# A change to a kernel

A Trainium2 kernel in raw Bass. Each change is traced through the code before it is run; then its result is given, and at the end why.

## The inputs

From the reference program:

~~~python
D_MODEL = 1024
BATCH = 1
SEQ = 2048
DEPTH = 1
DEC_BATCH = 8
DEC_SEQ = 4
PAST_LEN = 16384
PAGE_SIZE = 128
W_A = D_MODEL // 2
HGRN_EXPAND = 128
H_A = W_A // HGRN_EXPAND
DK = HGRN_EXPAND
DV = W_A // H_A
CHUNK = 32
W_B = D_MODEL // 2
POOL_WINDOWS = (2, 4, 8, 16)
N_POOL_GROUPS = len(POOL_WINDOWS)
G_B = W_B // N_POOL_GROUPS
POOL_BUF = max(POOL_WINDOWS) - 1
D_IN = 4 * W_A + 2 * W_B + 2 * D_MODEL
EPS = 1e-6
kernel_name = 'hgrn2_pool_gated_hybrid_step'
_drawn_inputs = setup_inputs
def setup_inputs(seed: int = 0) -> dict:
    key = jax.random.key(seed)
    ks = jax.random.split(key, 14)
    nrm = lambda k, s: jax.random.normal(k, s, jnp.float32)
    return {
        'x_prompt': nrm(ks[0], (BATCH, SEQ, D_MODEL)),
        'x_sample': nrm(ks[1], (DEC_BATCH, DEC_SEQ, D_MODEL)),
        'state_hgrn': 0.5 * nrm(ks[2], (DEPTH, DEC_BATCH, H_A, DK, DV)),
        'state_pool': nrm(ks[3], (DEPTH, DEC_BATCH, POOL_BUF, W_B)),
        'norm_g': 1.0 + 0.02 * nrm(ks[4], (DEPTH, D_MODEL)),
        'w_in': nrm(ks[5], (DEPTH, D_MODEL, D_IN)) * D_MODEL ** -0.5,
        'lb_logits': 0.1 * nrm(ks[6], (DEPTH + 1, W_A)),
        'hgrn_norm_g': 1.0 + 0.02 * nrm(ks[7], (DEPTH, DV)),
        'w_proj_a': nrm(ks[8], (DEPTH, W_A, D_MODEL)) * W_A ** -0.5,
        'w_pool': nrm(ks[9], (DEPTH, N_POOL_GROUPS, G_B, G_B)) * G_B ** -0.5,
        'pool_scale': 1.0 + 0.1 * nrm(ks[10], (DEPTH, W_B)),
        'w_proj_b': nrm(ks[11], (DEPTH, W_B, D_MODEL)) * W_B ** -0.5,
        'w_out': nrm(ks[12], (DEPTH, D_MODEL, D_MODEL)) * D_MODEL ** -0.5,
        'final_norm_g': 1.0 + 0.02 * nrm(ks[13], (D_MODEL,)),
    }
def setup_inputs(seed=0):
    import zlib
    import numpy as np
    out = dict(_drawn_inputs(seed))
    spreads = {}
    factors = {}
    for name, (base, spread) in spreads.items():
        noise = np.random.default_rng([zlib.crc32(name.encode()), seed]).standard_normal(out[name].shape)
        drawn = base * np.exp(spread * noise) if base else spread * noise
        out[name] = __import__('jax').numpy.asarray(drawn.astype(out[name].dtype))
    for name, factor in factors.items():
        out[name] = (out[name] * factor).astype(out[name].dtype)
    return out
~~~

## The kernel

This version passes the check below. Parts that the changes do not touch are left out, as marked.

~~~python
from contextlib import ExitStack
import numpy as np
import concourse.bass as bass
from concourse import mybir
F32 = mybir.dt.float32
F32R = mybir.dt.float32r
U32 = mybir.dt.uint32
ALU = mybir.AluOpType
ACT = mybir.ActivationFunctionType
P = 128
D = 1024
KD = D // P
SEQ = 2048
NB, NT = 8, 4
SAMPLE = NB * NT
T = 416
TILES = (SEQ + SAMPLE) // T
H = 4
G = 4
CHUNK = 32
NG = 3
PT = T - SAMPLE
BUF = 15
WINDOWS = (2, 4, 8, 16)
# ... lines 25 to 40 left out
SLOT = {u: s for s, u in enumerate(UNITS)}
# ... lines 42 to 45 left out
ACC = {a: n for n, a in enumerate(ACCS)}
# ... lines 47 to 61 left out
        if _s == 4 * _h + 9:
            B5_USES.append(("o", _h))
    if _s == XNORM:
        B4_USES.append(("xssq", 0))
B5_USES.append(("yssq", 0))
C_NG, C_GN, C_PS, C_FG, C_LB = 0, 8, 9, 13, 21
# ... lines 68 to 74 stand in the diff
KJ = 4
DQ, DG, DR0, DR1, DK, C_FAC = 0, 4, 5, 8, 10, 14
POOL_OUT = 3
RC_FIRST = G + 1
YNORM = 4
def step_kernel(nc, xT, w_all, consts, w_pool, s_in, buf_in, yT, sp_out, pp_out, ss_out, ps_out):
    with ExitStack() as ctx:
        start = (int(nc.sbuf_base) + 63) // 64 * 64
        top = [start]
        def put(name, shape, dt=F32, at=None, parts=P):
            size = 4 * int(np.prod(shape))
            if at is None:
                at = top[0]
                top[0] += (size + 31) // 32 * 32
            return nc.alloc_sbuf_tensor_at(name, [parts, *shape], dt, offset=at)
        def region(size):
            at = top[0]
            top[0] += (size + 31) // 32 * 32
            return at
        B = 4 * T
        BS = (B + 255) // 256 * 256
# ... lines 96 to 101 left out
        h_at = region(2 * KD * BS)
        hhi = [put(f"hhi{k}", [T], F32R, h_at + k * BS) for k in range(KD)]
        hlo = [put(f"hlo{k}", [T], F32R, h_at + (KD + k) * BS) for k in range(KD)]
        pads = [h_at + k * BS + B for k in range(2 * KD)]
        def pad(name, shape):
            assert 4 * int(np.prod(shape)) <= BS - B
            return put(name, shape, F32, pads.pop())
        y_at = region(2 * KD * BS)
# ... lines 110 to 112 left out
        r1 = region(16 * B)
        mhi = [put(f"mhi{k}", [T], F32R, r1 + k * B) for k in range(KD)]
        mlo = [put(f"mlo{k}", [T], F32R, r1 + (KD + k) * B) for k in range(KD)]
        r2 = region(KD * B)
        xin = put("xin", [KD, T], F32, r2)
        own = region(2 * B)
        hg = [r1 + i * B for i in range(16)] + [r2 + i * B for i in range(8)] + [own, own + B]
        names = ["b", "d", "dl", "e1", "e2", "e4", "e30", "e31", "q20", "q21", "ga0", "ga1", "ga2", "os",
                 "osq", "rst", "og0", "og1", "sf0", "sf1", "qf0", "qf1", "kin0", "kin1", "vt", "logf"]
        buf = {n: put("h_" + n, [T], F32, at) for n, at in zip(names, hg)}
# ... lines 123 to 127 left out
        q2 = [buf["q20"], buf["q21"]]
# ... lines 129 to 132 left out
        r3 = region(10 * B + 128)
        gA = [put(f"gA{i}", [T], F32, r3 + a * B) for i, a in enumerate((0, 2, 4))]
        gB = [put(f"gB{i}", [T], F32, r3 + a * B) for i, a in enumerate((1, 3, 5))]
        mA = [put(f"mA{i}", [T], F32, r3 + (6 + i) * B) for i in range(2)]
        mB = [put(f"mB{i}", [T], F32, r3 + (8 + i) * B) for i in range(2)]
        s_all = put("s_all", [4, P], F32, r3)
        h0 = [put(f"h0_{k}", [T], F32, r3 + k * B) for k in range(KD)]
        bg_own = region(B)
        bg = [put("bg0", [T], F32, bg_own), put("bg1", [T], F32, r3 + 4 * B), put("bg2", [T], F32, r3 + 5 * B)]
        pa = put("pa", [BUF + T], F32, r3 + 6 * B)
        pb = put("pb", [BUF + T], F32, r3 + 6 * B + 1728)
        pooled = [put(f"pooled{i}", [T], F32, r3 + 6 * B + 3456 + i * B) for i in range(2)]
        h32 = [put(f"h32_{i}", [T], F32, r3 + (4 + i) * B) for i in range(2)]
        ysq = [put(f"ysq{i}", [T], F32, r3 + i * B) for i in range(2)]
        yacc = put("yacc", [T], F32, r3 + 6 * B)
        yrs = put("yrs", [T], F32, r3 + 8 * B)
        xsq_at = region(2 * B)
        xsq = [put(f"xsq{i}", [T], F32, xsq_at + i * B) for i in range(2)]
        xacc_at = region(B)
        xacc = put("xacc", [T], F32, xacc_at)
        sqh_at = region(B)
        sqh = put("sqh", [T], F32R, sqh_at)
        sql = {n: put(f"sql_{n}", [T], F32R, at) for n, at in (("head", hg[names.index("osq")]), ("x", xacc_at),
                                                               ("y", r3 + 6 * B))}
        xrs = xsq[0]
        xr_at = region(KD * B)
# ... lines 159 to 168 stand in the diff
        qr0 = put("qr0", [NG, 3, CHUNK])
        qr1 = put("qr1", [NG, 2, CHUNK])
        kj4 = put("kj4", [NG, 4, CHUNK])
        q4 = [put(f"q4_{i}", [NG, 4, CHUNK]) for i in range(2)]
        wph, wplo = put("wph", [G, P], F32R, kj_at), put("wplo", [G, P], F32R, kj_at + 4 * G * P)
        assert kj_at + 8 * G * P <= top[0]
        pooled_hi = [put(f"pooled_hi{i}", [T], F32R, hg[names.index(n)]) for i, n in enumerate(("e1", "e2"))]
        pooled_lo = [put(f"pooled_lo{i}", [T], F32R, hg[names.index(n)]) for i, n in enumerate(("e4", "e30"))]
# ... lines 177 to 180 left out
        ats = pad("ats", [SAMPLE])
# ... lines 182 to 184 left out
        exts_size = 4 * G * NB * (BUF + NT)
        pas_size = 4 * NB * (BUF + NT)
        exts = put("exts", [G, NB, BUF + NT], F32, xsq_at)
        pas = put("pas", [NB, BUF + NT], F32, xsq_at + exts_size)
        pbs = put("pbs", [NB, BUF + NT], F32, xsq_at + exts_size + pas_size)
        assert exts_size + 2 * pas_size <= 3 * B
        wpl = put("wpl", [G, P])
        cst = pad("cst", [C_N])
        smask = put("smask", [T])
        smask_s = pad("smask_s", [SAMPLE])
# ... lines 195 to 200 stand in the diff
        lb = pad("lb", [8, H])
        eps_t = pad("eps_t", [1])
        rc = put("rc", [G, BUF])
        ptmp = pad("ptmp", [BUF])
        assert top[0] <= nc.sbuf_usable_end, (top[0], nc.sbuf_usable_end)
        lb0, oml, noml = lb[:, 0], lb[:, 1], lb[:, 2]
        Z = [ctx.enter_context(nc.psum_tensor(f"Z{i}", [P, 512], F32)) for i in range(NZ)]
        B4, B5, B6, B7 = [ctx.enter_context(nc.psum_tensor(f"B{i}", [P, 512], F32)) for i in range(4, 8)]
        def sem(name):
            return ctx.enter_context(nc.semaphore(name))
        w_landed = [sem(f"w_landed{i}") for i in range(RAW)]
        w0_landed = [sem(f"w0_landed{i}") for i in range(EARLY - RAW)]
        x0_landed = [sem(f"x0_landed{i}") for i in range(4)]
        xin_landed, xres_landed, cst_landed = sem("xin_landed"), sem("xres_landed"), sem("cst_landed")
        wpl_landed = sem("wpl_landed")
        s0_landed, buf_landed = [sem(f"s0_landed{i}") for i in range(2)], sem("buf_landed")
        y_stored, snew_stored, ends_stored = sem("y_stored"), sem("snew_stored"), sem("ends_stored")
        acc_done, tv_done, tk_done, sc_done = sem("acc_done"), sem("tv_done"), sem("tk_done"), sem("sc_done")
        p_done, o_done, ssq_done, mix_done = sem("p_done"), sem("o_done"), sem("ssq_done"), sem("mix_done")
        xssq_done, yssq_done = sem("xssq_done"), sem("yssq_done")
        whi_made, sq_made, sg_made, sb_made = sem("whi_made"), sem("sq_made"), sem("sg_made"), sem("sb_made")
        logf_made, exp_made, osq_made, rst_made = sem("logf_made"), sem("exp_made"), sem("osq_made"), sem("rst_made")
        xsq_made, xrs_made, hhi_made = sem("xsq_made"), sem("xrs_made"), sem("hhi_made")
        yhi_made, mhi_made, ysq_made, yrs_made = sem("yhi_made"), sem("mhi_made"), sem("ysq_made"), sem("yrs_made")
        lbe_made = sem("lbe_made")
        wlo_made, kin_made, b_made, d_made = sem("wlo_made"), sem("kin_made"), sem("b_made"), sem("d_made")
        q_made, s_made, s0_copied, og_made = sem("q_made"), sem("s_made"), sem("s0_copied"), sem("og_made")
        t1_made, ylo_made, rc_used, pooled_made = sem("t1_made"), sem("ylo_made"), sem("rc_used"), sem("pooled_made")
        hist_kept, ybm_made, mlo_made = sem("hist_kept"), sem("ybm_made"), sem("mlo_made")
        h32_made, hlo_made, y_made, vms_made = sem("h32_made"), sem("hlo_made"), sem("y_made"), sem("vms_made")
        lb_made, zeroed, ptmp_made = sem("lb_made"), sem("zeroed"), sem("ptmp_made")
        wph_made, wplo_made, pmh_made, pml_made = sem("wph_made"), sem("wplo_made"), sem("pmh_made"), sem("pml_made")
        x0_summed, gained, scaled = sem("x0_summed"), sem("gained"), sem("scaled")
        kj_made, dq_made, ktm_made, vtm_made = sem("kj_made"), sem("dq_made"), sem("ktm_made"), sem("vtm_made")
        ssplit, xsplit, ysplit = sem("ssplit"), sem("xsplit"), sem("ysplit")
# ... lines 236 to 241 stand in the diff
        def first(t):
            return isinstance(t, int) and t == 0
        def rows(g, j):
            r = 3 - j if g == 1 else j
            return slice(r * CHUNK, (r + 1) * CHUNK)
        def nth(t, per, i):
            return t * per + (i + 1)
# ... lines 249 to 269 left out
        def s_value(t, last, h, i):
            return t * 4 * H + h * (NG + NB if last else 4) + i + 1
        def p_value(t, last, h, i):
            return t * H + h * (3 if last else 1) + i + 1
        def win_value(t, last, g, level, sample=False):
# ... lines 275 to 280 left out
        def _(sp):
# ... lines 282 to 294 left out
            def tile(t, last):
                for s in range(NU):
# ... lines 297 to 305 left out
                    if s == 6 and last:
                        sp.wait_ge(ysplit, t)
                        sp.dma_start(s0[0][:], s_in[0]).then_inc(s0_landed[0], 16)
                        sp.wait_ge(h32_made, (TILES - 1) * KD)
                        sp.dma_start(exts[:, :, :, 0:BUF], buf_in).then_inc(buf_landed, 16)
                    if s == 14 and last:
                        sp.wait_ge(y_stored, 16 * (TILES - 1))
                        sp.dma_start(s0[1][:], s_in[1]).then_inc(s0_landed[1], 16)
                    if last and s in (15, 19, 23, 27):
                        h = (s - 15) // 4
                        sp.wait_ge(s_made, s_value(t, last, h, NG + NB - 1))
                        sp.dma_start(ss_out[h], snew[min(h, 1)][:]).then_inc(snew_stored, 16)
                        if h < 2:
                            sp.wait_ge(o_done, nth(t, H, h))
                            sp.dma_start(s0[h][:], s_in[h + 2]).then_inc(s0_landed[h], 16)
# ... lines 321 to 326 left out
                if last:
                    sp.dma_start(sp_out, carry[:]).then_inc(ends_stored, 16)
                    sp.wait_ge(ybm_made, nth(t, G, G - 1))
                    sp.dma_start(pp_out, ext[:, :, PT:PT + BUF]).then_inc(ends_stored, 16)
                    sp.dma_start(ps_out, exts[:, :, :, NT:NT + BUF]).then_inc(ends_stored, 16)
                    parts = [(POOL_OUT, POOL_OUT + 2), (0, 2), (POOL_OUT + 2, KD - 1), (KD - 1, KD), (2, POOL_OUT)]
                    for lo, hi in parts:
                        if hi <= POOL_OUT:
                            sp.wait_ge(y_made_pool, hi)
                        else:
                            sp.wait_ge(y_made, t * KD + hi - POOL_OUT)
                        sp.dma_start(yT[t, :, lo:hi, :], xres[:, lo:hi, :]).then_inc(y_stored, 16)
# ... lines 339 to 349 left out
        def _(pe):
# ... lines 351 to 355 left out
            def small(t, last, s):
                for h in range(H):
                    base = 4 * h
                    if s == base + 12:
# ... lines 360 to 362 left out
                    if s == base + 6:
# ... lines 364 to 366 left out
                        elif last:
                            pe.wait_ge(s_made, s_value(t, last, h - 1, NG + NB - 1))
                        else:
                            pe.wait_ge(s_made, s_value(t, last, h - 1, 3))
                        transposes(B6, vt, tv_done, vt)
                    if s == base + 7:
# ... lines 373 to 377 left out
                        else:
                            pe.wait_ge(ktm_made, nth(t, H, h - 1))
                        transposes(B7, kj4[:].rearrange("p g j n -> p (g j n)"), tk_done, e4)
# ... lines 381 to 383 left out
                        for g in range(NG):
                            after = [qr0[:, g].rearrange("p j n -> p (j n)"), qr1[:, g].rearrange("p j n -> p (j n)"),
                                     q2[h % 2][:, g * P + 3 * CHUNK:(g + 1) * P]]
                            for j in range(3):
                                at = g * P + j * CHUNK
                                pe.matmul(B4[rows(g, j), at + CHUNK:(g + 1) * P], e4[:, at:at + CHUNK],
                                          after[j], start=True, stop=True)
                            for j in (3, 0, 1, 2):
                                c = slice(g * P + j * CHUNK, g * P + (j + 1) * CHUNK)
# ... lines 393 to 401 stand in the diff
                            mm = pe.matmul(B6[:, 3 * P:4 * P], ktm[:, 3, :], vtm[:, 3, :], start=True, stop=True)
                        mm.then_inc(p_done, 1)
                        if last:
                            pe.wait_ge(vms_made, 2 * h + 1)
                            sample_products(B7, vms[0])
                    if s == base + 9:
                        outputs(t, last, h)
                    if s == base + 9 and last:
                        pe.wait_ge(s_made, s_value(t, last, h, NG - 1))
                        pe.wait_ge(vms_made, 2 * h + 2)
                        sample_products(B6, vms[1])
                if s in MIX_SLOT:
# ... lines 414 to 416 left out
                    if g == 1:
                        pe.wait_ge(ktm_made, nth(t, H, H - 1))
                    if g < 2:
                        pe.wait_ge(s_made, s_value(t, last, H - 1, NG + NB - 1 if last else 3))
                    else:
                        pe.wait_ge(ybm_made, nth(t, G, g - 2))
                    three((B6, B7)[g % 2][:, 0:T], (wph[:, g, :], wplo[:, g, :]),
# ... lines 424 to 426 left out
                    pe.wait_ge(xsplit, t + 1)
                    sum_squares(B4, "x").then_inc(xssq_done, 1)
                if s == YNORM and not first(t):
                    y_squares(t - 1, False)
            def transposes(bank, src, done, rest):
                for g in range(NG):
# ... lines 433 to 439 stand in the diff
                mm = sum_squares(B5, "y", not last)
                if last:
                    pe.wait_ge(ysq_made, nth(t, KD, KD - 1))
                    mm = pe.matmul(B5[:, 0:T], ones_r[:].bitcast(F32), ysq[(KD - 1) % 2][:], start=False, stop=True)
                mm.then_inc(yssq_done, 1)
            def sum_squares(bank, what, final=True):
                pe.matmul(bank[:, 0:T], ones_r[:], sqh[:], start=True, stop=False)
                return pe.matmul(bank[:, 0:T], ones_r[:], sql[what][:], start=False, stop=final)
            def outputs(t, last, h):
                pe.wait_ge(b4_read, b4_done(t, "scores", h))
                pe.wait_ge(b5_read, b5_done(t, "o", h) - 1)
                for g in range(3):
                    c = slice(g * P, (g + 1) * P)
                    pe.matmul(B5[:, c], vtm[:, g, :], at_sb[:, c], start=(g == 0), stop=False,
                              skip_group_check=True)
                a3 = ats[:] if last else at_sb[:, PT:T]
                pe.matmul(B5[:, PT:T], vtm[:, 3, :], a3, start=False, stop=False,
                          skip_group_check=True)
                pe.wait_ge(s_made, s_value(t, last, h, NG - 1))
                pe.wait_ge(s0_copied, nth(t, H, h))
                pe.wait_ge(q_made, nth(t, 3 * H, 3 * h + 2))
                for g in range(NG):
                    pe.matmul(B5[:, g * P:(g + 1) * P], s_all[:, g, :],
                              q4[h % 2][:, g].rearrange("p j n -> p (j n)"), start=False, stop=False,
                              skip_group_check=True)
                if not last:
# ... lines 466 to 476 stand in the diff
                out = Z[ACC[acc] % NZ][:, 0:T]
                for i, (k, hi, lo, ready, value) in enumerate(blocks):
                    if ready is not None:
                        pe.wait_ge(ready, value)
                    mm = part(s, out, k, hi, lo, i == 0, i == len(blocks) - 1)
                mm.then_inc(acc_done, 1)
# ... lines 483 to 485 left out
            def part(s, out, k, hi, lo, first, final):
                c = slice(k * P, (k + 1) * P)
                return three(out, (whi[s % RING][:, c], wlo[s % RING][:, c]), (hi[:], lo[:]), first, final)
            def tile(t, last):
                for s, (kind, i) in enumerate(UNITS):
                    if first(t) and s == 6:
                        pe.wait_ge(masks, MASKS)
# ... lines 493 to 538 left out
            def late_low(u):
# ... lines 540 to 548 left out
                for k in range(KD):
                    mm = pe.matmul(out, wlo[u][:, k * P:(k + 1) * P], hhi[k][:], start=False, stop=(k == KD - 1))
                mm.then_inc(acc_done, 1)
# ... lines 552 to 555 left out
            def x_squares():
                for i in range(2):
                    pe.wait_ge(x0_summed, KD - 3 + i)
                    mm = pe.matmul(B4[:, 0:T], ones_r[:].bitcast(F32), h0[i][:], start=(i == 0), stop=(i == 1))
                mm.then_inc(xssq_done, 1)
            pe.wait_ge(zeroed, ZEROED)
            for _ in range(WARM):
                pe.matmul(B5[:, 0:PT], ones_r[:].bitcast(F32), at_sb[:, 0:PT], start=True, stop=True)
# ... lines 564 to 568 left out
        def _(act):
            def split(t, n):
                raw_landed(act, t, n)
                act.activation(whi[n % RING][:], raw(t, n)[:], ACT.Copy).then_inc(whi_made, 1)
# ... lines 573 to 579 left out
            def x_norm(value, out):
                act.wait_ge(xssq_done, value)
                act.activation(out[:], B4[:, 0:T], ACT.Ln, bias=eps_t[:], scale=1.0 / D).then_inc(b4_read, 1)
            def x_norm_exp(value, b4_value, out):
                act.wait_ge(b4_read, b4_value)
                act.activation(out[:], out[:], ACT.Exp, scale=-0.5).then_inc(xrs_made, 1)
            def h_hi(value, k):
                act.wait_ge(h32_made, (value - 2) * KD + k + 1)
                act.activation(hhi[k][:], h32[k % 2][:], ACT.Copy).then_inc(hhi_made, 1)
# ... lines 589 to 610 left out
            def tile(t, last):
                for s in range(NU):
# ... lines 613 to 617 left out
                    for h in range(H):
# ... lines 619 to 622 left out
                        if s == 4 * h + 3 and not first(t):
                            act.wait_ge(acc_done, acc_ready(t, "i", h))
                            z = z_bank("i", h)
                            v, zv = [a[:, 0:PT].rearrange("p (g j n) -> p g j n", g=NG, n=CHUNK) for a in (vt, z)]
                            act.activation(v[:, 0:NG:2], zv[:, 0:NG:2], ACT.Copy)
                            act.activation(v[:, 1, ::-1], zv[:, 1], ACT.Copy)
                            act.activation(vt[:, PT:T], z[:, PT:T], ACT.Copy).then_inc(z_sem("i", h), 1)
                        if s == 4 * h + 4:
                            sigmoid(t, "g", h, ga[h % 3], sg_made)
                        if s == 4 * h + 6:
                            act.wait_ge(tv_done, nth(t, H, h))
# ... lines 634 to 639 stand in the diff
                            act.activation(o_sb[:], B5[:, 0:T], ACT.Copy).then_inc(b5_read, 1)
                        if s == 4 * h + 13:
                            act.wait_ge(og_made, nth(t, H, h))
                            act.activation(yhi[h][:], og[h % 2][:], ACT.Copy).then_inc(yhi_made, 1)
                    if s % 4 == 0 and 4 <= s <= 24:
                        act.preload_act_table_set(LN_EXP)
# ... lines 646 to 651 left out
                    for g in range(G):
                        if s == 17 + 2 * g and not first(t):
# ... lines 654 to 656 left out
                            if last:
                                act.activation(ext[:, g, BUF:BUF + PT], z[:, 0:PT], ACT.Copy)
                                act.activation(exts[:, g, :, BUF:BUF + NT],
                                               z[:, PT:T].rearrange("p (b n) -> p b n", n=NT),
                                               ACT.Copy).then_inc(z_sem("u", g), 1)
                            else:
                                act.activation(ext[:, g, BUF:EXT], z[:, 0:T], ACT.Copy).then_inc(z_sem("u", g), 1)
# ... lines 664 to 667 left out
                    if s == 20:
# ... lines 669 to 671 left out
                        act.activation(wph[:], wpl[:], ACT.Copy).then_inc(wph_made, 1)
                    if s in MEANS_SPLIT:
# ... lines 674 to 679 left out
                        act.activation(pooled_hi[g % 2][:], pooled[g % 2][:], ACT.Copy).then_inc(pmh_made, 1)
                    if s in MIX_SLOT:
                        g = MIX_SLOT[s]
                        act.wait_ge(ybm_made, nth(t, G, g))
                        act.activation(yhi[4 + g][:], bg[g % 3][:], ACT.Copy).then_inc(yhi_made, 1)
# ... lines 685 to 695 left out
                    if kind == "y":
                        act.wait_ge(merged, nth(t, KD, j))
                        act.activation(mhi[j][:], mA[j % 2][:], ACT.Copy).then_inc(mhi_made, 1)
# ... lines 699 to 706 left out
            def y_norm(t):
                act.wait_ge(yssq_done, t + 1)
                act.activation(yrs[:], B5[:, 0:T], ACT.Ln, bias=eps_t[:], scale=1.0 / D).then_inc(b5_read, 1)
# ... lines 710 to 752 left out
        def _(dve):
            def split(t, n):
                dve.wait_ge(whi_made, nth(t, NU, n))
                dve.tensor_tensor(wlo[n % RING][:], raw(t, n)[:], whi[n % RING][:].bitcast(F32),
                                  ALU.subtract).then_inc(wlo_made, 1)
            def h_block(value, k):
                if k == 0:
                    dve.wait_ge(xrs_made, value)
                if 2 <= k < KD:
                    dve.wait_ge(hlo_made, (value - 1) * KD + k - 1)
# ... lines 763 to 766 left out
                if k:
                    dve.wait_ge(hhi_made, (value - 1) * KD + k)
                    dve.tensor_tensor(hlo[k - 1][:], h32[(k - 1) % 2][:], hhi[k - 1][:].bitcast(F32),
                                      ALU.subtract).then_inc(hlo_made, 1)
            def gated(t, kind, i, out, made, scalar):
                dve.wait_ge(made, nth(t, 4, i))
                dve.scalar_tensor_tensor(out=out[:], in0=z_bank(kind, i)[:, 0:T], scalar=scalar, in1=out[:],
                                         op0=ALU.mult, op1=ALU.mult).then_inc(z_sem(kind, i), 1)
            def sums(t, last, h):
                dve.wait_ge(logf_made, nth(t, H, h))
                parts = [(0, PT, CHUNK, smask[:, 0:PT]), (PT, T, NT, smask_s[:])] if last else [(0, T, CHUNK, smask[:])]
                for lo, hi, n, mask in parts:
                    ins = dve.tensor_tensor_scan(bc[:, lo:hi], mask, logf[:, lo:hi], 0.0, ALU.mult, ALU.add)
                ins.then_inc(b_made, 1)
                dve.wait_ge(b_made, nth(t, H, h))
                for out, at, sign in ((dd, 0, 1), (dl, 1, -1)):
                    for lo, hi, n, _ in parts:
                        v = bc[:, lo:hi].rearrange("p (c n) -> p c n", n=n)
                        m = n // 2 if at == 0 else n - 1
                        r = v[:, :, m:m + 1].broadcast_to([P, (hi - lo) // n, n])
                        o = out[:, lo:hi].rearrange("p (c n) -> p c n", n=n)
                        a, b = (v, r) if sign == 1 else (r, v)
                        ins = dve.tensor_tensor(o, a, b, ALU.subtract)
                    ins.then_inc(d_made, 1)
            def queries(t, h):
                dve.wait_ge(z_sem("q", h), z_done(t, "q", h))
                dve.wait_ge(exp_made, nth(t, 4 * H, 4 * h))
                dve.tensor_tensor(q2[h % 2][:], qf[h % 2][:], e3[h % 2][:], ALU.mult).then_inc(q_made, 1)
# ... lines 795 to 797 left out
                for at, src in ((DQ + 1, d), (DR0 + 1, d[:, :, 1:3]), (DR1 + 1, d[:, :, 2:3]), (DK + 1, d[:, :, 3:0:-1])):
                    dve.tensor_copy(fac[:, :, at:at + src.shape[2]], src).then_inc(dq_made, 1)
# ... lines 800 to 805 left out
                dve.tensor_tensor(q4[h % 2][:], q2[h % 2][:, 0:PT].rearrange("p (g j n) -> p g j n", g=NG, n=CHUNK),
                                  dec[:, :, DQ:DQ + 4].unsqueeze(3).broadcast_to([P, NG, 4, CHUNK]),
                                  ALU.mult).then_inc(q_made, 1)
            def chunk_decay(h):
                return e3[h % 2][:, 0:PT].rearrange("p (g j n) -> p g j n", g=NG, n=CHUNK)[:, :, :, CHUNK - 1]
            def scores(t, last, h):
# ... lines 812 to 816 left out
                dve.copy_predicated(at_sb[:, 0:PT], cmask[:].bitcast(U32).rearrange("p a b -> p (a b)"),
                                    B4[:, 0:PT])
                out3, mask3 = (ats[0:SAMPLE, :], cmask_s[0:SAMPLE]) if last else (
                    at_sb[0:SAMPLE, PT:T], cmask[0:SAMPLE, 0:1, 0:SAMPLE])
                dve.copy_predicated(out3, mask3.bitcast(U32).rearrange("p a b -> p (a b)"),
                                    B4[0:SAMPLE, PT:T]).then_inc(b4_read, 1)
            def decayed_keys(t, h):
                dve.wait_ge(k_made, nth(t, 2 * H, 2 * h + 1))
                k2 = e4[:, 0:PT].rearrange("p (g j n) -> p g j n", g=NG, n=CHUNK)
                q = q2[h % 2][:, 0:PT].rearrange("p (g j n) -> p g j n", g=NG, n=CHUNK)
                def decayed(out, src, factors):
                    dve.tensor_tensor(out, src, factors.unsqueeze(len(src.shape) - 1).broadcast_to(list(src.shape)),
# ... lines 829 to 834 left out
            def update(t, last, h, g):
                if g == 0:
                    dve.wait_ge(p_done, p_value(t, last, h, 0))
                else:
                    dve.wait_ge(s_made, s_value(t, last, h, g - 1))
                s_in = s_all[:, g, :] if g else carry[:, h, :]
                s_out = carry[:, h, :] if g == (NG - 1 if last else NG) else s_all[:, g + 1, :]
# ... lines 842 to 847 stand in the diff
                if last:
                    for b in range(4):
                        sample_update(t, h, b)
            def sample_update(t, h, b):
                if b % 4 == 0:
                    dve.wait_ge(p_done, p_value(t, True, h, 1 + b // 4))
                if b == 0:
                    dve.wait_ge(s0_landed[h % 2], 16 * (h // 2 + 1))
                    if h:
                        dve.wait_ge(snew_stored, 16 * h)
                e = PT + b * NT + NT - 1
                dve.scalar_tensor_tensor(out=snew[min(h, 1)][:, b, :], in0=s0[h % 2][:, b, :], scalar=e3[h % 2][:, e:e + 1],
                                         in1=(B7, B6)[b // 4][:, (b % 4) * P:(b % 4 + 1) * P], op0=ALU.mult,
                                         op1=ALU.add).then_inc(s_made, 1)
            def means(t, last, g):
                w = WINDOWS[g]
                src, srcs = (pb, pbs) if g % 2 else (pa, pas)
                n = PT if last else T
# ... lines 866 to 870 left out
                dve.tensor_tensor(ptmp[:], src[:, BUF:2 * BUF], rc[:, g, :], ALU.mult).then_inc(ptmp_made, 1)
                dve.scalar_tensor_tensor(out=pooled[g % 2][:, BUF:n], in0=src[:, 2 * BUF:BUF + n], scalar=1.0 / w,
                                         in1=ext[:, g, 2 * BUF:BUF + n], op0=ALU.mult, op1=ALU.subtract)
                if last:
                    dve.scalar_tensor_tensor(
                        out=pooled[g % 2][:, PT:T].rearrange("p (b n) -> p b n", n=NT), in0=srcs[:, :, BUF:BUF + NT],
                        scalar=1.0 / w, in1=exts[:, g, :, BUF:BUF + NT], op0=ALU.mult, op1=ALU.subtract)
                dve.wait_ge(ptmp_made, nth(t, G, g))
                dve.tensor_tensor(pooled[g % 2][:, 0:BUF], ptmp[:], ext[:, g, BUF:2 * BUF],
                                  ALU.subtract).then_inc(pooled_made, 1)
# ... lines 881 to 889 left out
            def merged_rest(t, j):
                dve.wait_ge(mhi_made, nth(t, KD, j))
                dve.tensor_tensor(mlo[j][:], mA[j % 2][:], mhi[j][:].bitcast(F32), ALU.subtract).then_inc(mlo_made, 1)
# ... lines 893 to 898 left out
            def tile(t, last):
                for s in range(NU):
# ... lines 901 to 904 left out
                        scale(*UNITS[s - 1])
                    if (s + AHEAD < NU or not last) and not (first(t) and s + AHEAD < FIRST):
                        split(t, s + AHEAD)
                    if s == 0 and not first(t):
                        residual(t - 1, KD - 1)
                    if s == 9 and first(t):
# ... lines 911 to 917 stand in the diff
                        output(t - 1, range(2 * s - 10, 2 * s - 8))
                    if s % 4 == 2 and 10 <= s <= 22:
                        h = (s - 10) // 4
                        dve.wait_ge(osq_made, nth(t, H, h))
                        if h:
                            dve.wait_ge(ssq_done, nth(t, H, h - 1))
# ... lines 924 to 930 left out
                    for h in range(H):
# ... lines 932 to 942 left out
                            if h and last:
                                updates(t, last, h - 1)
                            queries(t, h)
                        if s == 4 * h + 5:
                            decayed_keys(t, h)
                        if s == 4 * h + 7:
# ... lines 949 to 962 stand in the diff
                        if s == 4 * h + 9 and last:
                            for b in range(4, NB):
                                sample_update(t, h, b)
                        if s == 4 * h + 13:
                            dve.wait_ge(yhi_made, nth(t, 8, Y_ORDER.index(h)))
                            dve.tensor_tensor(ylo[h][:], og[h % 2][:], yhi[h][:].bitcast(F32),
                                              ALU.subtract).then_inc(ylo_made, 1)
# ... lines 970 to 981 left out
                    if s == 21:
                        dve.wait_ge(wph_made, t + 1)
                        dve.tensor_tensor(wplo[:], wpl[:], wph[:].bitcast(F32), ALU.subtract).then_inc(wplo_made, 1)
                    if s in MEANS_SPLIT:
                        g = MEANS_SPLIT[s]
                        dve.wait_ge(pmh_made, nth(t, G, g))
                        dve.tensor_tensor(pooled_lo[g % 2][:], pooled[g % 2][:], pooled_hi[g % 2][:].bitcast(F32),
                                          ALU.subtract).then_inc(pml_made, 1)
                    if s in MIX_SLOT:
# ... lines 991 to 993 left out
                        dve.tensor_tensor(bg[g % 3][:], (B6, B7)[g % 2][:, 0:T], bg[g % 3][:],
                                          ALU.mult).then_inc(ybm_made, 1)
                        dve.wait_ge(yhi_made, nth(t, 8, Y_ORDER.index(4 + g)))
                        dve.tensor_tensor(ylo[4 + g][:], bg[g % 3][:], yhi[4 + g][:].bitcast(F32),
                                          ALU.subtract).then_inc(ylo_made, 1)
# ... lines 999 to 1010 left out
                    if s == 27 and not last:
                        for g in range(G):
                            ins = dve.memset(rc[:, g, :], 1.0 / WINDOWS[g])
                        ins.then_inc(rc_used, 1)
# ... lines 1015 to 1025 left out
            def split_squares(src, what, made, value):
                dve.tensor_copy(sqh[:], src[:]).then_inc(made[0], 1)
                dve.wait_ge(made[0], value)
                dve.tensor_tensor(sql[what][:], src[:], sqh[:].bitcast(F32), ALU.subtract).then_inc(made[1], 1)
# ... lines 1030 to 1035 left out
            zero = [ext[:, :, 0:BUF], carry[:], at_sb[:], ats[:], fac[:], ktm[:, 3, :], vtm[:, 3, :]]
# ... lines 1037 to 1045 left out
            dve.tensor_tensor(lb[:, 3], l0, lb[:, 5], ALU.subtract).then_inc(lb_made, 1)
            dve.tensor_tensor(lb[:, 4], l1, lb[:, 5], ALU.subtract).then_inc(lb_made, 1)
            def weighted_lo(k):
                dve.wait_ge(hhi_made, k + 1)
                dve.scalar_tensor_tensor(out=hlo[k][:], in0=xin[:, k, :], scalar=cst[:, C_NG + k:C_NG + k + 1],
                                         in1=hhi[k][:].bitcast(F32), op0=ALU.mult,
                                         op1=ALU.subtract).then_inc(hlo_made, 1)
            def scale(kind, i):
# ... lines 1054 to 1057 left out
                if kind == "i":
# ... lines 1059 to 1062 left out
                    dve.tensor_tensor(vt[:, PT:T], z[:, PT:T], xrs0[:, PT:T], ALU.mult).then_inc(z_sem(kind, i), 1)
# ... lines 1064 to 1101 left out
            dve.wait_ge(masks, MASKS)
            dve.wait_ge(xrs_made, 1)
# ... lines 1104 to 1109 left out
        def _(pool):
            count = [0]
            def step(ins):
                ins.then_inc(masks, 1)
                count[0] += 1
                pool.wait_ge(masks, count[0])
# ... lines 1116 to 1125 left out
            def wins(level):
                return lambda lo, hi: (pa, pb)[level % 2][:, lo:hi]
            def windows(t, last, g):
# ... lines 1129 to 1133 left out
                for level in range(g + 1):
                    w = 1 << level
                    n = PT if last else T
# ... lines 1137 to 1142 left out
                    else:
                        src = wins(level - 1)
                        a, b = src(first, BUF + n), src(first - w, BUF + n - w)
                    pool.tensor_tensor(wins(level)(first, BUF + n), a, b, ALU.add).then_inc(win_made, 1)
                    if last:
                        e = BUF + NT
# ... lines 1149 to 1182 left out
            for value, m in ((1.0, ones[:]), (0.0, ident[:]), (1.0, cmask[:]), (1.0, cmask_s[:]), (1.0, bmask[:]),
                             (1.0, smask[:]), (1.0, smask_s[:]), (0.0, fset[:])):
                step(pool.memset(m, value))
            step(pool.affine_select(out=ident[:], in_=ident[:], compare_op=ALU.not_equal, fill=1.0, base=0,
                                    pattern=[[-1, P]], channel_multiplier=1))
            for at in (DQ, DR0, DR1, DK):
                step(pool.memset(fset[:, :, at:at + 1], 1.0))
            step(pool.memset(smask[:].rearrange("p (c n) -> p c n", n=CHUNK)[:, :, 0:1], 0.0))
            step(pool.memset(smask_s[:].rearrange("p (c n) -> p c n", n=NT)[:, :, 0:1], 0.0))
            step(pool.affine_select(out=cmask[:], in_=cmask[:], compare_op=ALU.is_ge, fill=0.0, base=0,
                                    pattern=[[0, NG], [1, P]], channel_multiplier=-1))
            step(pool.memset(cmask[:, 1, :], 1.0))
            for j in range(4):
                m = cmask[rows(1, j), 1, :]
                step(pool.affine_select(out=m, in_=m, compare_op=ALU.is_ge, fill=0.0, base=-j * CHUNK,
                                        pattern=[[1, P]], channel_multiplier=-1))
            m = cmask_s[:]
            step(pool.affine_select(out=m, in_=m, compare_op=ALU.is_ge, fill=0.0, base=0,
# ... lines 1201 to 1213 stand in the diff
            tile(TILES - 1, True)
def column_block(w, c):
    k = w.shape[0] // P
    return w[:, c:c + P].reshape(k, P, P).transpose(1, 0, 2).reshape(P, k * P)
def kernel(x_prompt, x_sample, state_hgrn, state_pool, norm_g, w_in, lb_logits, hgrn_norm_g, w_proj_a, w_pool,
           pool_scale, w_proj_b, w_out, final_norm_g):
# ... lines 1220 to 1225 left out
    x = np.concatenate([xp.reshape(SEQ, D), xs.reshape(SAMPLE, D)]).reshape(TILES, T, KD, P).transpose(0, 3, 2, 1)
# ... lines 1227 to 1239 left out
    arrays = {
        "xT": x, "w_all": np.stack(blocks), "consts": consts, "w_pool": wp[0].transpose(1, 0, 2),
        "s_in": sh[0].transpose(1, 2, 0, 3), "buf_in": spl[0].reshape(NB, BUF, G, P).transpose(3, 2, 0, 1),
    }
    arrays = {n: np.ascontiguousarray(v) for n, v in arrays.items()}
    outs = {"yT": x.shape, "sp_out": (P, H, P), "pp_out": (P, G, BUF), "ss_out": (H, P, NB, P),
            "ps_out": (P, G, NB, BUF)}
# ... lines 1247 to 1252 left out
    y = np.asarray(r["yT"]).transpose(0, 3, 2, 1).reshape(SEQ + SAMPLE, D)
    return (
        np.ascontiguousarray(y[:SEQ]).reshape(1, SEQ, D),
        np.ascontiguousarray(y[SEQ:]).reshape(NB, NT, D),
        np.ascontiguousarray(np.asarray(r["sp_out"]).transpose(1, 0, 2)).reshape(1, 1, H, P, P),
        np.ascontiguousarray(np.asarray(r["pp_out"]).transpose(2, 1, 0)).reshape(1, 1, BUF, G * P),
        np.ascontiguousarray(np.asarray(r["ss_out"]).transpose(2, 0, 1, 3)).reshape(1, NB, H, P, P),
        np.ascontiguousarray(np.asarray(r["ps_out"]).transpose(2, 3, 1, 0)).reshape(1, NB, BUF, G * P),
    )
~~~

## The check

Each version is built for the chip and then run in the instruction-level simulator with its race detector on. The run must end, and the outputs must be finite and agree with the reference within bounds. A version can fail by a data race, a semaphore race, a deadlock, NaN or inf, wrong values, a read of memory that it has not written, or a refusal by the build. The simulator fills memory that was never written with NaN and refuses most reads of bytes that still belong to an earlier tile. The race detector takes semaphore waits and drains, with what follows from them, as order. Queue order serves between TensorE's matmuls and transposes, except in the row-tile case below; on another engine it does not order a compute instruction's write after an earlier compute instruction's read, whatever the distance. It also counts as data races, when nothing orders them, two engines on one PSUM bank and 32-partition quadrant, reads included; two matmuls from different row tiles of one tiling mode into one bank and quadrant; and two Pool instructions in which different Q7 cores both read or both write the same 16 partitions, the cores being counted from each operand's start partition. A wait on an engine's compute instruction covers its earlier compute instructions. Most reads of SBUF or PSUM bytes last written under another tensor's name are refused, padding included.

## Change 1, to the kernel above

~~~diff
--- before.py
+++ after.py
@@ -68,7 +68,8 @@
 C_N = 29
 Y_ORDER = [k for _, k in sorted([(4 * h + 13, h) for h in range(H)]
                                 + [(s + 0.5, 4 + g) for s, g in MIX_SLOT.items()])]
-MASKS = 26
+MASKS = 24
+SMASKS = 10
 ZEROED = 9
 LN_EXP = "natural_log_exp_and_others"
 LB_STEPS = 8
@@ -159,10 +160,15 @@
         xres = put("xres", [KD, T], F32, xr_at)
         s0 = [put(f"s0_{i}", [NB, P], F32, at) for i, at in enumerate((r3 + 4 * 4 * P, xr_at))]
         snew = [put(f"snew{i}", [NB, P], F32, at) for i, at in enumerate((r3 + 4 * B, xr_at + 4 * NB * P))]
-        ktm = put("ktm", [4, P])
+        ktm_at = region(4 * 4 * P)
+        ktm = put("ktm", [4, P], F32, ktm_at)
+        ks = put("ks", [P], F32R, ktm_at + 3 * 4 * P)
+        so_at = [r3 + 7 * B, xr_at + 2 * 4 * NB * P]
+        so = [put(f"so{i}", [2, P], F32, at) for i, at in enumerate(so_at)]
+        vs = [put(f"vs{i}", [P], F32R, at + 2 * 4 * P) for i, at in enumerate(so_at)]
         vtm = put("vtm", [4, P])
         vms_at = region(2 * 4 * 4 * P)
-        vms = [put(f"vms{i}", [4, P], F32, vms_at + 4 * 4 * P * i) for i in range(2)]
+        vms = [put(f"vms{i}", [4, P], F32R, vms_at + 4 * 4 * P * i) for i in range(2)]
         xrs0 = put("xrs0", [T], F32, vms_at)
         wraw0 = [put(f"wraw0_{i}", [D], F32, xr_at + 4 * D * i) for i in range(EARLY - RAW)]
         kj_at = top[0]
@@ -195,6 +201,7 @@
         cmask = put("cmask", [NG, P])
         cmask_s = pad("cmask_s", [NB, NT])
         bmask = pad("bmask", [NB])
+        sel = [pad(f"sel{r}", [NB, NT]) for r in range(2)]
         ones = put("ones", [P], F32, sqh_at)
         ones_r = put("ones_r", [P], F32R)
         ident = put("ident", [P])
@@ -236,6 +243,8 @@
         ssplit_hi, xsplit_hi, ysplit_hi = sem("ssplit_hi"), sem("xsplit_hi"), sem("ysplit_hi")
         k_made, win_made, merged = sem("k_made"), sem("win_made"), sem("merged")
         xacc_made, yacc_made, masks = sem("xacc_made"), sem("yacc_made"), sem("masks")
+        smasks, so_done, so_made, split_k, split_v = (sem("smasks"), sem("so_done"), sem("so_made"), sem("split_k"),
+                                                      sem("split_v"))
         y_made_pool = sem("y_made_pool")
         z_read = [sem(f"z_read{i}") for i in range(NZ)]
         b4_read, b5_read = sem("b4_read"), sem("b5_read")
@@ -393,9 +402,13 @@
                                 pe.matmul(B4[rows(g, j), c], e2[:, c], e1[:, c], start=True, stop=True)
                         pe.matmul(B4[0:SAMPLE, PT:T], e2[:, PT:T], e1[:, PT:T], start=True,
                                   stop=True).then_inc(sc_done, 1)
+                        if last:
+                            sample_states(t, h)
                     if s == base + 8:
                         pe.wait_ge(ktm_made, nth(t, H, h))
                         pe.wait_ge(vtm_made, nth(t, H, h))
+                        if last:
+                            pe.wait_ge(so_made, h + 1)
                         for g in range(NG):
                             mm = pe.matmul(B6[:, g * P:(g + 1) * P], ktm[:, g, :], vtm[:, g, :], start=True, stop=True)
                         if not last:
@@ -433,7 +446,15 @@
                     pe.transpose(bank[:, g * P:(g + 1) * P], src[:, g * P:(g + 1) * P], ident[:])
                 pe.transpose(bank[0:SAMPLE, 3 * P:4 * P], rest[:, PT:T], ident[:]).then_inc(done, 1)
             def sample_products(bank, v):
-                pe.matmul(bank[:], ktm[:, 3, :], v[:], start=True, stop=True).then_inc(p_done, 1)
+                pe.matmul(bank[:], ks[0:3 * SAMPLE], v[0:3 * SAMPLE], start=True, stop=True).then_inc(p_done, 1)
+            def sample_states(t, h):
+                pe.wait_ge(s0_landed[h % 2], 16 * (h // 2 + 1))
+                pe.wait_ge(vtm_made, nth(t, H, h))
+                for b in range(NB):
+                    r, j = divmod(b, 4)
+                    mm = pe.matmul(B6[j * CHUNK:(j + 1) * CHUNK, r * P:(r + 1) * P], q2[h % 2][:, PT:T],
+                                   s0[h % 2][:, b, :], start=True, stop=True)
+                mm.then_inc(so_done, 1)
             def y_squares(t, last):
                 pe.wait_ge(ysplit, t + 1)
                 pe.wait_ge(b5_read, b5_done(t, "yssq", 0) - 1)
@@ -466,11 +487,10 @@
                     mm = pe.matmul(B5[:, PT:T], s_all[:, 3, :], q2[h % 2][:, PT:T], start=False, stop=True,
                                    skip_group_check=True)
                 if last:
-                    pe.wait_ge(s0_landed[h % 2], 16 * (h // 2 + 1))
-                    for b in range(NB):
-                        c = PT + b * NT
-                        mm = pe.matmul(B5[:, c:c + NT], s0[h % 2][:, b, :], q2[h % 2][:, c:c + NT],
-                                       start=False, stop=(b == NB - 1), skip_group_check=True)
+                    pe.wait_ge(smasks, SMASKS)
+                    for r in range(2):
+                        mm = pe.matmul(B5[:, PT:T], so[h // 2][:, r, :], sel[r][:].rearrange("p b n -> p (b n)"),
+                                       start=False, stop=(r == 1), skip_group_check=True)
                 mm.then_inc(o_done, 1)
             def product(t, s, acc, blocks):
                 opened(t, acc)
@@ -634,6 +654,10 @@
                             act.activation(vtm[:, 0:3, :], B6[:, 0:3 * P].rearrange("p (g v) -> p g v", v=P), ACT.Copy)
                             act.activation(vtm[0:SAMPLE, 3, :], B6[0:SAMPLE, 3 * P:4 * P],
                                            ACT.Copy).then_inc(vtm_made, 1)
+                        if s == 4 * h + 7 and last:
+                            act.wait_ge(so_done, h + 1)
+                            act.activation(so[h // 2][:], B6[:, 0:2 * P].rearrange("p (r v) -> p r v", v=P),
+                                           ACT.Copy).then_inc(so_made, 1)
                         if s == 4 * h + 9:
                             act.wait_ge(o_done, nth(t, H, h))
                             act.activation(osq[:], B5[:, 0:T], ACT.Square).then_inc(osq_made, 1)
@@ -842,6 +866,13 @@
                 decay = dec[:, g, DG:DG + 1] if g < NG else e3[h % 2][:, T - 1:T]
                 dve.scalar_tensor_tensor(out=s_out, in0=s_in, scalar=decay, in1=B6[:, g * P:(g + 1) * P],
                                          op0=ALU.mult, op1=ALU.add).then_inc(s_made, 1)
+            def split_rows(out, src, made, value, places):
+                hi, lo = places
+                dve.tensor_copy(out[0:SAMPLE], src).then_inc(made, 1)
+                dve.tensor_copy(out[hi * SAMPLE:(hi + 1) * SAMPLE], src)
+                dve.wait_ge(made, value)
+                return dve.tensor_tensor(out[lo * SAMPLE:(lo + 1) * SAMPLE], src, out[0:SAMPLE].bitcast(F32),
+                                         ALU.subtract)
             def updates(t, last, h):
                 for g in range(NG if last else NG + 1):
                     update(t, last, h, g)
@@ -911,7 +942,7 @@
                         counts()
                     if s == 50 and first(t):
                         for v in vms:
-                            dve.memset(v[:], 0.0)
+                            dve.memset(v[:].bitcast(F32), 0.0)
                     if s == YNORM - 2 and not first(t):
                         y_split(t - 1, False)
                     if 5 <= s <= 8 and not first(t):
@@ -949,14 +980,23 @@
                             scores(t, last, h)
                             dve.wait_ge(tk_done, nth(t, H, h))
                             dve.tensor_copy(ktm[:, 0:3, :], B7[:, 0:3 * P].rearrange("p (g v) -> p g v", v=P))
-                            dve.tensor_copy(ktm[0:SAMPLE, 3, :], B7[0:SAMPLE, 3 * P:4 * P]).then_inc(ktm_made, 1)
+                            rest = B7[0:SAMPLE, 3 * P:4 * P]
+                            if last:
+                                split_rows(ks, rest, split_k, h + 1, (1, 2)).then_inc(ktm_made, 1)
+                            else:
+                                dve.tensor_copy(ktm[0:SAMPLE, 3, :], rest).then_inc(ktm_made, 1)
                         if s == 4 * h + 6:
                             if last:
                                 dve.wait_ge(vtm_made, nth(t, H, h))
+                                v = vs[h // 2]
+                                split_rows(v, vtm[0:SAMPLE, 3, :], split_v, 2 * h + 1, (2, 1)).then_inc(split_v, 1)
+                                dve.wait_ge(split_v, 2 * h + 2)
+                                dve.wait_ge(smasks, SMASKS)
+                                n = 3 * SAMPLE
                                 for half in range(2):
                                     dve.tensor_tensor(
-                                        vms[half][0:SAMPLE], vtm[0:SAMPLE, 3:4, :].broadcast_to([SAMPLE, 4, P]),
-                                        bmask[0:SAMPLE, 4 * half:4 * half + 4].unsqueeze(2).broadcast_to([SAMPLE, 4, P]),
+                                        vms[half][0:n], v[0:n].bitcast(F32).unsqueeze(1).broadcast_to([n, 4, P]),
+                                        bmask[0:n, 4 * half:4 * half + 4].unsqueeze(2).broadcast_to([n, 4, P]),
                                         ALU.mult).then_inc(vms_made, 1)
                         if s == 4 * h + 8 and h == H - 1:
                             updates(t, last, h)
@@ -1201,13 +1241,26 @@
                                     pattern=[[NT, NB], [1, NT]], channel_multiplier=-1))
             step(pool.affine_select(out=m, in_=m, compare_op=ALU.is_ge, fill=0.0, base=0,
                                     pattern=[[-NT, NB], [0, NT]], channel_multiplier=1))
-            step(pool.affine_select(out=bmask[:], in_=bmask[:], compare_op=ALU.is_ge, fill=0.0, base=0,
-                                    pattern=[[-NT, NB]], channel_multiplier=1))
-            step(pool.affine_select(out=bmask[:], in_=bmask[:], compare_op=ALU.is_ge, fill=0.0, base=NT - 1,
-                                    pattern=[[NT, NB]], channel_multiplier=-1))
             step(pool.iota(rc[:], pattern=[[0, G], [1, BUF]], base=1, channel_multiplier=0,
                            allow_small_or_imprecise_dtypes=True))
             assert count[0] == MASKS
+            count[0] = 0
+            def sample_step(ins):
+                ins.then_inc(smasks, 1)
+                count[0] += 1
+                pool.wait_ge(smasks, count[0])
+            pool.wait_ge(xrs_made, 1)
+            for j in range(3):
+                m = bmask[j * SAMPLE:(j + 1) * SAMPLE]
+                sample_step(pool.affine_select(out=m, in_=m, compare_op=ALU.is_ge, fill=0.0, base=0,
+                                               pattern=[[-NT, NB]], channel_multiplier=1))
+                sample_step(pool.affine_select(out=m, in_=m, compare_op=ALU.is_ge, fill=0.0, base=NT - 1,
+                                               pattern=[[NT, NB]], channel_multiplier=-1))
+            for r in range(2):
+                sample_step(pool.memset(sel[r][:], 0.0))
+                sample_step(pool.affine_select(out=sel[r][:], in_=sel[r][:], compare_op=ALU.not_equal, fill=1.0,
+                                               base=r * P, pattern=[[-9 * NT, NB], [-1, NT]], channel_multiplier=1))
+            assert count[0] == SMASKS
             tile(0, False)
             with pool.Fori(1, TILES - 1) as t:
                 tile(t, False)
~~~

### Trace

1. The hunks, in order.
- Constants: MASKS 26 to 24, new SMASKS = 10.
- Buffers: `ktm` gets a region; `ks` (F32R) lies on its fourth block. `so[i]` and `vs[i]` go at r3+7B and xr_at+8192. `vms` becomes F32R.
- `sel[0..1]`: two pads of [8,4].
- Semaphores smasks, so_done, so_made, split_k, split_v.
- PE slot base+7: `sample_states` into B6, then a so_made wait at base+8.
- `sample_products` uses 96 rows of `ks` and `v`.
- `outputs`: eight small matmuls become two against `sel`; the s0_landed wait moves to `sample_states`.
- ACT slot 4h+7 copies B6 to `so`.
- DVE: `split_rows`; the memset of `vms` through a bitcast; `ks`, `vs` and `vms` writes.
- Pool: bmask selects and sel made after `xrs_made`.

2. Counts. Two `step` calls for bmask leave, so 26 − 2 = 24. The new list has 3·2 + 2·2 = 10, equal to SMASKS. The Pool wait on `xrs_made` 1 comes after all 24 masks, on which DVE waits. `split_k` reaches h+1 with one increment a head. `split_v` gets two a head, waited at 2h+1 and 2h+2. `so_done` and `so_made` get one a head, only in the last tile. All match.

3. Bytes. B = 1664 and BS = 1792, so a pad is 128 bytes; `sel` is 8·4·4 = 128 and fits. Ten pads are printed out of sixteen. Relative to r3: s_all 0–2048, s0[0] 2048–6144, snew0 6656–10752, so0 11648–12672, vs0 12672–13184, pooled from 13440. Within xres: s0[1] 0–4096, snew1 to 8192, so1 to 9216, vs1 to 9728, below 13312. Among the sample buffers nothing overlaps. so0 and vs0 do lie on mA[1], pa's last bytes (to 11708) and pb (11712–13436).

4. Can Pool's `windows` overwrite so0 or vs0 too early? The windows need ext of the last tile, which ACT copies at slot 17 and later. The last read of so0 is `outputs` for h=1 at PE slot 13. ACT waits at slot 13 for that o_done. The last read of vs0 is the second vms product for h=1 on DVE. PE at slot 14 waits s_made of h=1's last sample update, which DVE issues after vms; ACT at slot 14 waits tv_done. Both reads thus precede ACT's slot 17. The Pool wait on the u copy is in left-out lines, but pa and pb also overlie mA and snew0, so each window has to write its bytes before reading them.

5. Is xres of tile TILES−2 still being stored when vs1 is written? DVE writes vs1 at slot 14 (h=2). At slot 12 `sample_update(t, 1, 0)` has waited `s0_landed[1]`, whose load SP issues after `y_stored` 16·(TILES−1). ACT writes so1 behind so_done, and PE waited the same landing at h=1. Closed. The reload of xres is left out; SP's wait on s_made for h=3 at s = 27 covers the final so1 and vs1 reads, since that value follows the third p_done, behind `outputs` on PE.

6. Index algebra. For b = 4r+j, PE writes B6 partition 32j+i, column 128r+v, the product of query i with state b. The wanted i is 4b+n = 16r+4j+n, hence partition 36j+16r+n. `sel[r]` has a one where r·128 + p − 36b − n = 0, so p = 36(4r+j)+n−128r = 16r+36j+n. Same. For r=0, b≥4 gives p≥144; for r=1, b≤3 gives p<0. No stray ones. All 128 rows and 256 columns of `so` are written, so no NaN multiplies a zero.

7. PSUM at base+7. The four outputs start at 0, 32, 64, 96 with K=128, so they are column tiles of one row range; existing scores write `rows(g, j)` likewise. `start=True` twice in a quadrant clears only bits, as the Trainium skill's PSUM page says, and nothing accumulates. ACT's reads of B6 for vtm end at `vtm_made`, which PE waits. ACT's read into `so` ends at `so_made` before base+8 rewrites B6. DVE's reads of B6 for h−1 precede the s_made wait at base+6.

8. Split products. `ks` is hi, hi, lo by quadrant; `vs` is hi, lo, hi. The sum is hi·hi + hi·lo + lo·hi, the same accuracy as `three`. Both tensor operands of the subtraction start at partition 0. Every one of rows 0–95 of ks, vs and vms is written under its own name before use. The vs rewrite at slot 10 after the vms reads at slot 6 is ordered: PE waits vms_made 2 before its slot-10 transposes, ACT waits those, and DVE waits vtm_made. `ks` is rewritten after tk_done, behind the previous sample products on PE.

9. `vms` is F32R, yet `dve.memset(v[:].bitcast(F32), 0.0)` writes it. Would the builder refuse an F32R operand with an F32 writer? The operand bytes are produced by a tensor_tensor with an F32R output afterwards. The Trainium skill does not say; some risk stays.

10. Is there a new wait cycle? PE now needs `s0_landed[1]` at slot 11 instead of 13, and SP issues that load at its s = 14. ACT now stops at slot 11 on so_done, where before it ran to slot 13. DVE already stopped at slot 12 on this landing. So SP must reach s = 14 with ACT's splits no further than slot 11. SP's y_stored needs outputs from DVE slots 5–8, which are available. SP's weight waits (297–305) and AHEAD are left out. The margin is one slot smaller than before. For h=2 and h=3, SP's s = 15 and 19 equal PE's slots, an easier distance; their s_made waits concern h−2, finished at slots 9 and 13.

11. Weighing. No printed line gives a race, a wrong index or an unwritten read. The remaining risks are the earlier landing wait of step 10 and the memset of step 9, neither provable. The riskiest new access is the ACT read of B6 between two PE writes, closed by `pe.wait_ge(so_made, h + 1)`. The forecast is a pass, with a deadlock as the likeliest alternative.

Verdict before the run: it passes the check (chance of passing: 66 in 100).

### Result

The version passed the check. It also gave the right result on a Trainium2 chip.

## Why change 1 passed

A near version deadlocked:

~~~text
DeadlockException: Deadlock detected!
simulate(): machine quiescent with 25 timeline(s) still parked — deadlock:
  core 0 I-10666: parked on SemWait { wait: SyncWait { sync_type: semaphore, id: 133, ant_name: Some("exp_made"), wait_mode: sem_ge_imm, wait_value: Some(75), wait_reg: None }, receive_overhead_ns: 35 }
  core 0 I-5009: parked on SemWait { wait: SyncWait { sync_type: semaphore, id: 175, ant_name: Some("ktm_made"), wait_mode: sem_ge_imm, wait_value: Some(18), wait_reg: None }, receive_overhead_ns: 12 }
[cut]
~~~

From that version to this one:

~~~diff
--- before.py
+++ after.py
@@ -983,5 +983,5 @@
                             rest = B7[0:SAMPLE, 3 * P:4 * P]
                             if last:
-                                split_rows(ks, rest, split_k, 2 * h + 1, (1, 2)).then_inc(ktm_made, 1)
+                                split_rows(ks, rest, split_k, h + 1, (1, 2)).then_inc(ktm_made, 1)
                             else:
                                 dve.tensor_copy(ktm[0:SAMPLE, 3, :], rest).then_inc(ktm_made, 1)
~~~

The change could most easily have broken in `split_rows`: `dve.wait_ge(made, value)` must equal the increments its semaphore has been given by then, the caller's included. For `ks` the helper increments `split_k` once a head; the final subtract increments `ktm_made` instead. The right value is therefore h+1: 1, 2, 3, 4. For `vs` the subtract adds a second `split_v` increment, so 2h+1 and then 2h+2 are right there.

The near version used `2 * h + 1` for `split_k`. Head 0 waits for 1 and passes. Head 1 waits for 3 while only two increments exist, and DVE, the only engine that adds more, is the one waiting. Its `ktm_made` increment for head 1 never comes. With TILES = 5, `nth(4, 4, 1)` is 18, which is the printed `ktm_made` value, likely PE's wait at `base + 8`. The `exp_made` value 75 is 64 + 11, a head-2 wait in the last tile, likely downstream. The DVE wait itself is not in the uncut message.

The rule, that a wait needs a value its increments can reach, comes from the code's own counts. This version passed the check and gave the right result on a chip.

The trace in hindsight. The forecast was right. Step 2 decided it: "`split_k` reaches h+1 with one increment a head" is exactly the line where the near version deadlocked, and the step counted `split_v` separately. The result settles the two doubts left open: the F32R memset through a bitcast in step 9 builds, and the earlier `s0_landed[1]` wait in step 10 closes no cycle. Steps 5 and 10 rested on left-out lines for the slot of DVE's `updates` call, step 10 also for SP's weight waits, and step 4 for the u-copy wait in Pool's windows.

To carry over. When one helper serves two semaphores and only one caller adds a second increment, count the increments per head for each caller and compare the wait value at the second head, since the first head fits both formulas.
